# A change to a kernel

A Trainium2 kernel in raw Bass. Each change is traced through the code before it is run; then its result is given, and at the end why.

## The inputs

From the reference program:

~~~python
D_MODEL = 1024
BATCH = 1
SEQ = 512
DEPTH = 2
N_MIXERS = 2
SSM_GROUP = 16
SSM_GROUPS = D_MODEL // SSM_GROUP
SSM_STATE = 64
CONV_WIDTH = 3
FFN_HIDDEN = ((8 * D_MODEL + 3 * 256 - 1) // (3 * 256)) * 256
N_SSM_LAYERS = (DEPTH + 1) // 2
N_CONV_LAYERS = DEPTH // 2
RMS_EPS = 1e-6
DT_MIN = 1e-3
DT_MAX = 1e-1
N_ATTN_LAYERS = (DEPTH + 1) // 2
N_HGRN_LAYERS = DEPTH // 2
ATTN_HEAD_DIM = 64
ATTN_HEADS = D_MODEL // ATTN_HEAD_DIM
DILATED_PATTERNS = ((128, 1), (512, 4), (2048, 16))
N_GROUPS = len(DILATED_PATTERNS)
ROPE_THETA = 10000.0
HGRN_EXPAND = 128
HGRN_HEADS = D_MODEL // HGRN_EXPAND
HGRN_DK = HGRN_EXPAND
HGRN_DV = D_MODEL // HGRN_HEADS
HGRN_CHUNK = 64
D_FF = 4 * D_MODEL
LN_EPS = 1e-5
DEEPNORM_ALPHA = (2 * DEPTH) ** 0.25
DEEPNORM_BETA = (8 * DEPTH) ** -0.25
F32 = jnp.float32
_drawn_inputs = setup_inputs
def setup_inputs(seed=0):
    out = dict(first_inputs(seed))
    for name, value in second_inputs(seed + 1).items():
        if name != "x":
            out[name + "_2"] = value
    return out
def setup_inputs(seed=0):
    import zlib
    import numpy as np
    out = dict(_drawn_inputs(seed))
    spreads = {}
    factors = {'norm1_g': 4.498,
     'norm2_g': 6.319,
     'b_ada': 2.91,
     'ssm_a_re': 64.0,
     'ssm_a_im': 47.384,
     'ssm_log_step': 55.64,
     'ssm_b_re': 64.0,
     'ssm_b_im': 64.0,
     'ssm_c_re': 64.0,
     'ssm_c_im': 64.0,
     'final_g': 2.819,
     'hgrn_norm_g_2': 24.077,
     'lb_logits_2': 8.0}
    for name, (base, spread) in spreads.items():
        noise = np.random.default_rng([zlib.crc32(name.encode()), seed]).standard_normal(out[name].shape)
        drawn = base * np.exp(spread * noise) if base else spread * noise
        out[name] = __import__('jax').numpy.asarray(drawn.astype(out[name].dtype))
    for name, factor in factors.items():
        out[name] = (out[name] * factor).astype(out[name].dtype)
    return out
~~~

## The kernel

This version passes the check below. Parts that the changes do not touch are left out, as marked.

~~~python
import itertools
import math
from contextlib import ExitStack
import numpy as np
from concourse import mybir
from concourse.alu_op_type import AluOpType as ALU
F32 = mybir.dt.float32
F32R = mybir.dt.float32r
BF16 = mybir.dt.bfloat16
I32 = mybir.dt.int32
ACT = mybir.ActivationFunctionType
AX = mybir.AxisListType
# ... lines 13 to 25 left out
N_ADA_PE = 8
# ... lines 27 to 61 left out
    before = 0 if n == 1 else 10 + 12 * (n - 2)
# ... lines 63 to 67 left out
    before = 0 if n == 1 else 8 + 10 * (n - 2)
# ... lines 69 to 85 left out
def build(nc, xT, xU, cT, cC, adap, adaw, bada, norms, s5a, s5bc, s5d, wstream, convw, lnp, hgn, lbl,
          rot, masks, hmask, consts, jsel, gsel, out):
    with ExitStack() as ctx:
        masks = masks.bitcast(BF16)
        def sem(name):
            return ctx.enter_context(nc.semaphore(name))
# ... lines 92 to 103 left out
        S5D = sb("S5D", [P, KT])
# ... lines 105 to 112 left out
        PS = ctx.enter_context(nc.psum_tensor("PS", [P, 8, 512], F32))
# ... lines 114 to 136 left out
        GS = sb("GS", [P, P + 8], c=s5)
        ABg = sb("ABg", [P, 8, 16], c=s5)
        JS = sb("JS", [1, 8, P], c=s5)
        prm = sb("prm", [P, 24, 32], c=s5)
        AP_ = sb("AP_", [P, 2, 9, 32], c=s5)
        QP = sb("QP", [P, 2, 8, 32], c=s5)
# ... lines 143 to 164 left out
        nv = sb("nv", [P, 3, T])
        mu = sb("mu", [P, T])
        SQA = nv[:, 1, :]
        at = ExitStack()
        ROT = tmp[:, 2:4, :]
        MK = sb("MK", [P, 4, 512], BF16, c=at)
        QK = sb("QK", [P, 6, T], c=at)
        V0 = sb("V0", [P, 6, P], c=at)
        V12 = sb("V12", [P, 4, 2 * P], c=at)
        QKT = ([QKb[x // 2][:, x % 2, :] for x in range(6)], [QK[:, x, :] for x in range(6)])
        swp = (mu, Rn)
        Pr = (nv[:, 0, :], nv[:, 1, :])
        PT = (nv[:, 2, :], sq[:, 0, :])
        V0T = sq[:, 1, :]
        sm = sb("sm", [P, 2, 4], c=at)
        at.close()
        hg = ExitStack()
        HM = sb("HM", [P, 4, P], c=hg)
        RST = sb("RST", [P, T], c=hg)
        HQ, HKD, HKE, HS0, HS1 = (sb(n, [P, T], c=hg) for n in ("HQ", "HKD", "HKE", "HS0", "HS1"))
        Hq = (HQ, sq[:, 1, :])
        Hkd = (HKD, tmp[:, 1, :])
        Hke = (HKE, tmp[:, 2, :])
        Hf = (HS1, nv[:, 0, :])
        Hb = (HS0, tmp[:, 0, :])
        Heb = (tmp[:, 3, :], nv[:, 2, :])
        Hemb = (mu, nv[:, 1, :])
        HkT = (HS0, mu)
        Ham = (HS1, tmp[:, 0, :])
        Hv = (nv[:, 0, :], nv[:, 2, :])
        Hln = (nv[:, 1, :], HS0)
        Hr = (Rn, HS1)
        Hon = tmp[:, 3, :]
        HV = sb("HV", [P, 4, 256], c=hg)
        SS = sb("SS", [P, 7, P], c=hg)
        hg.close()
        cv = ExitStack()
        CVb = sb("CVb", [P, 2 + T], c=cv)
        adab = sb("adab", [P, 2, HALF], c=cv)
        c_act2 = sb("c_act2", [P, D], c=cv)
        bada2 = sb("bada2", [P, 80], c=cv)
        cv.close()
        consts_in = sem("consts_in")
# ... lines 208 to 214 stand in the diff
        ada2_in = [sem("ada2_in0"), sem("ada2_in1")]
        ada2_used, c2_in, c2_act = sem("ada2_used"), sem("c2_in"), sem("c2_act")
        split_h = sem("split_h")
        split_l = sem("split_l")
        acc_ready = sem("acc_ready")
        free_act = sem("free_act")
        free_dve = sem("free_dve")
        out_done = sem("out_done")
        v_ord = sem("v_ord")
        a_ord = sem("a_ord")
        nm_x = sem("nm_x")
        nm_sq = sem("nm_sq")
        nm_sa = sem("nm_sa")
        nm_mm = sem("nm_mm")
        nm_xs = sem("nm_xs")
        nm_mean = sem("nm_mean")
        nm_v = sem("nm_v")
        nm_r0 = sem("nm_r0")
        nm_t = sem("nm_t")
        nm_h = sem("nm_h")
        nm_l = sem("nm_l")
        nm_xb = sem("nm_xb")
        nm_m2, nm_ctr, nm_y = sem("nm_m2"), sem("nm_ctr"), sem("nm_y")
        acc_half = sem("acc_half")
        class Order:
            def __init__(self, eng, s):
                self.eng, self.s, self.n = eng, s, 0
            def step(self, ins):
                ins.then_inc(self.s, 1)
                self.n += 1
            def sync(self):
                self.eng.wait_ge(self.s, self.n)
            def link(self, ins):
                self.step(ins)
# ... lines 249 to 255 stand in the diff
        hid_h = sem("hid_h")
        hid_l = sem("hid_l")
        at_s = {n: sem("at_" + n) for n in (
            "swap",
            "qf",
            "swf",
            "qk",
            "v0t",
            "v0x",
            "v0",
            "v",
            "s",
            "max",
            "p",
            "pn",
            "pt",
            "ptc",
            "o",
            "otl")}
        def by_block(a, f):
            return a[:, 256 * f:256 * f + 256].rearrange("p (b r n) -> p r b n", b=4, r=2)
        def by_class2(a, f):
            return a[:, 256 * f:256 * f + 256].rearrange("p (r b n) -> p r b n", r=2, b=4)
        def w_part(w, wa, p, h, n):
            if P_ATTN <= p < P_ATTNO:
                return wa[p % 2][:, h * n:(h + 1) * n]
            return w[:, p % 2, h * HALF:h * HALF + n]
        def w_high(p, h, n):
            return w_part(Wh, WhA, p, h, n)
        def w_low(p, h, n):
            return w_part(Wl, WlA, p, h, n)
        def attn_bank(un, i):
            return (11 * un + i) % 4
        hg_s = {n: sem("hg_" + n) for n in (
            "sf",
            "f",
            "k1",
            "ln",
            "b",
            "bd",
            "ex",
            "sg",
            "qd",
            "ke",
            "kd",
            "v",
            "a",
            "kt",
            "ktc",
            "kv",
            "am",
            "st",
            "o",
            "sq",
            "oc",
            "ms",
            "v2",
            "r0",
            "on",
            "gh",
            "gl")}
        block = ctx.enter_context(nc.Block())
        def by_class(a):
            return a.rearrange("p (r n) -> p n r", r=4)
        def qcoef(t, c):
            return QP[:, c, :, 4 * t:4 * t + 4].rearrange("p j (i o) -> p i j o", o=1).broadcast_to([P, 4, 8, 16])
        QPP = PS[:, 0, 0:384].rearrange("p (c j i) -> p c j i", c=2, j=8)
        def qcoef_ps(t, c):
            return QPP[:, c, :, 4 * t - 8:4 * t - 4].rearrange("p j (i o) -> p i j o", o=1).broadcast_to([P, 4, 8, 16])
        def bmat(t, c):
            return BC[:, c, 4 * t:4 * t + 4, :].rearrange("p i (o h) -> p i o h", o=1).broadcast_to([P, 4, 8, 16])
        def class_half(a, h):
            return a.rearrange("p (r n) -> p n r", r=4)[:, 64 * h:64 * h + 64, :]
        def class_columns(a, h):
            return a.rearrange("p (r n) -> p r n", r=4)[:, :, 64 * h:64 * h + 64]
        def half_tile(p, h, i):
            return PS[:, 4 * (p % 2) + 2 * h + i // 2, (i % 2) * H2:(i % 2) * H2 + H2]
        def twice(a):
            return a.rearrange("p (o n) -> p o n", o=1).broadcast_to([P, 2, H2])
        def centred(i):
            return PS[:, 4 * (N_PAIRS % 2) + 2 + i, :].rearrange("p (m n) -> p m n", m=2)
        HID = {"A": 0, "CV": 22, "B": 30, "C": 52, "D": 84}
        @block.sync
# ... lines 339 to 344 stand in the diff
                sp.dma_start(raw[:, a, :], adap[a]).then_inc(raw_in[a], 16)
            sp.dma_start(BC[:, :, :, :], s5bc).then_inc(bc_in, 16)
# ... lines 347 to 353 stand in the diff
                sp.dma_start(raw[:, a % 2, :], adap[a]).then_inc(raw_in[a % 2], 16)
            sp.dma_start(XU[:, 0:16, :], xU[:, 0:16, :]).then_inc(xu_in, 16)
            sp.dma_start(XU[:, 16:64, :], xU[:, 16:64, :]).then_inc(xu2_in, 16)
            for dst, src in ((LNP[:, :, :], lnp), (CW[:, :, :], convw), (HG[:, :], hgn), (LB[:, 0:2, :], lbl)):
                sp.dma_start(dst, src).then_inc(late_in, 16)
            def load(p, widths):
                for h in range(2):
                    if isinstance(p, int) and p == 0:
                        sp.wait_ge(ada_pe, N_ADA_PE - 1 + h)
                    else:
                        sp.wait_ge(split_l, 2 * p - 1 + h)
                    sp.dma_start(raw[:, h, 0:widths[h]], wstream[p][:, h * HALF:h * HALF + widths[h]]).then_inc(raw_in[h], 16)
            def load_run(first, end):
                with sp.Fori(0, end - first) as i:
                    load(first + i, half_width(first))
            def load_swiglu(first):
                load_run(first, first + 15)
                load(first + 15, half_width(first + 15))
                load(first + 16, half_width(first + 16))
            load(0, half_width(0))
            load_run(1, P_FFN_A)
            load_swiglu(P_FFN_A)
            load_run(P_CONV, P_CONVO)
            load_run(P_CONVO, P_FFN_B)
            load_swiglu(P_FFN_B)
            load(P_ATTN, half_width(P_ATTN))
            load(P_ATTN + 1, half_width(P_ATTN + 1))
            sp.wait_ge(hid_l, HID["C"])
            for dst, src in ((ROT[:, :, :], rot[:, :, :]), (MK[:, :, :], masks[:, :, :])):
                sp.dma_start(dst, src).then_inc(late_in, 16)
            load_run(P_ATTN + 2, P_ATTNO)
            load_run(P_ATTNO, P_FFN_C + 2)
            sp.wait_ge(nm_x, tiles_done(5, 7, 1))
            for dst, src in ((HM[:, :, :], hmask[:, 0:4 * P].rearrange("p (r k) -> p r k", r=4)), (RST[:, :], hmask[:, 4 * P:4 * P + T])):
                sp.dma_start(dst, src).then_inc(late_in, 16)
            load_run(P_FFN_C + 2, P_HGRN)
            load(P_HGRN, half_width(P_HGRN))
            load_run(P_HGRN + 1, P_HGRNO - 1)
            load_run(P_HGRNO - 1, N_PAIRS)
            sp.wait_ge(nm_l, normed_done(8, 7, 0))
            sp.dma_start(out[:, :, half(0)], X[:, :, half(0)]).then_inc(out_done, 16)
            for k in range(0, KT, 2):
                if k < 6:
                    sp.wait_ge(nm_l, normed_done(8, k + 1, 1))
                else:
                    sp.wait_ge(nm_y, 2)
                sp.dma_start(out[:, k:k + 2, half(1)], X[:, k:k + 2, half(1)]).then_inc(out_done, 16)
            sp.wait_ge(out_done, 16 * 5)
        @block.tensor
        def _(pe):
            mm = nc.tensor.matmul
            def norm_sums(n, h):
                ln, b, c = LN_INDEX.get(n), norm_bank(n, h), half(h)
                pe.wait_ge(nm_x, tiles_done(n, 7, h))
                if h == 0:
                    if ln is not None:
                        pe.wait_ge(nm_xs, 2 * ln + 1)
                        mm(PS[:, b + 1, c], ones_d, nv[:, 0, c], start=True, stop=True).then_inc(nm_mean, 1)
                    pe.wait_ge(nm_sa, square_adds_done(n, 7, 0))
                    mm(PS[:, b, c], ones_d, SQA[:, c], start=True, stop=True).then_inc(nm_mm, 1)
                    return
                pe.wait_ge(nm_sa, square_adds_done(n, 6, h))
                mm(PS[:, b, c], ones_d, SQA[:, c], start=True, stop=False)
                if ln is not None:
                    pe.wait_ge(nm_xs, 2 * ln + h + 1)
                    mm(PS[:, b + 1, c], ones_d, nv[:, 0, c], start=True, stop=False)
                    mm(PS[:, b + 1, c], ones_d, X[:, KT - 1, c], start=False, stop=True).then_inc(nm_mean, 1)
                pe.wait_ge(nm_sq, squares_done(n, 7, h))
                mm(PS[:, b, c], ones_d, sq[:, 1, c], start=False, stop=True).then_inc(nm_mm, 1)
            pe.wait_ge(cst_in, 16)
            for k in range(KT):
                pe.wait_ge(nm_sq, k + 1)
# ... lines 426 to 433 stand in the diff
                        last = mm(PS[:, 5, 0:NC_S5], JS[:, j, :], rr[:, j, :], start=j == 0, stop=j == CL - 1)
                    last.then_inc(s5_s["ru"], 1)
                if 2 <= k < 6:
                    pe.wait_ge(land_in[k - 2], 16)
                    w = ada_land[k - 2][:, :]
                else:
                    pe.wait_ge(raw_in[k % 2], 16 if k < 2 else 32)
                    w = raw[:, k % 2, :]
                for a in range(4):
                    last = mm(PS[32 * a:32 * a + 32, 3, :], csb[:, k, :], w[:, a * T:(a + 1) * T], start=k == 0, stop=k == KT - 1, skip_group_check=True)
                last.then_inc(ada_pe, 1)
            pe.wait_ge(s5_s["row"], 1)
            for j in range(4):
                last = mm(PS[:, 4, 4 * j:4 * j + 4], arow[:, j * P:(j + 1) * P], ident.rearrange("p (a x) -> p a x", a=4)[:, :, 0], start=True, stop=True)
            last.then_inc(s5_s["col"], 1)
            def s5_transposes(t, c):
                pe.wait_ge(s5_s[("f", "f1")[c]], t + 1)
                if t or c:
                    pe.wait_ge(s5_s["ftc"], 2 * t + c)
                for i in range(4):
                    last = nc.tensor.transpose(PS[:, 1, i * P:(i + 1) * P], Ft[:, t % 2, c, i, :, :].rearrange("p j h -> p (j h)"), ident)
                last.then_inc(s5_s["tr"], 1)
            def s5_lags(t):
                b = t % 2
                pe.wait_ge(s5_s["bb"], t + 1)
                if t:
                    pe.wait_ge(s5_s["kf"], t)
                first = (BC[:, 2], nC[:, 1])
                for c in range(2):
                    for e in range(2):
                        r = slice(64 * e, 64 * e + 64)
                        mm(PS[r, 3, 0:64], Bb[r, b, c, :], first[c][r, 4 * t:4 * t + 4, :].rearrange("p i h -> p (i h)"),
                           start=c == 0, stop=c == 1, skip_group_check=True)
                pe.wait_ge(s5_s["e"], t + 1)
                for c in range(2):
                    for e in range(2):
                        r = slice(64 * e, 64 * e + 64)
                        last = mm(PS[r, 3, 64:], Bb[r, b, c, :], Et[r, b, c, 0:7, :, :].rearrange("p l i h -> p (l i h)"),
                                  start=c == 0, stop=c == 1, skip_group_check=True)
                last.then_inc(s5_s["kx"], 1)
            def s5_increments(t):
                b = t % 2
                pe.wait_ge(s5_s["ftc"], 2 * t + 2)
                pe.wait_ge(s5_s["u"], t + 1)
                if t:
                    pe.wait_ge(s5_s["xin"], t)
# ... lines 480 to 488 left out
            mm(PS[:, 5, P:2 * P], GS[:, 0:P], ABg[:, :, :].rearrange("p g a -> p (g a)"), start=True, stop=True).then_inc(s5_s["sel"], 1)
            pe.wait_ge(s5_s["abu"], 1)
            s5_increments(0)
            for t in range(KT):
# ... lines 493 to 498 left out
                pe.wait_ge(s5_s["xin"], t + 1)
                if t:
                    pe.wait_ge(s5_s["yi"], t)
# ... lines 502 to 506 left out
                last.then_inc(s5_s["inter"], 1)
# ... lines 508 to 510 left out
                pe.wait_ge(s5_s["us"], t + 1)
                if t:
                    pe.wait_ge(s5_s["gl"], t)
# ... lines 514 to 520 left out
                pe.wait_ge(s5_s["yi"], t + 1)
# ... lines 522 to 631 left out
            for j in range(3):
                product(P_SSM + j, j % 2, KT, 4, Gh, Gl, by_k=j == 0,
                        ready=(lambda k: pe.wait_ge(s5_s["gl"], k + 1)) if j == 0 else None)
# ... lines 635 to 932 left out
            def out_fill(i):
                if i == 0:
                    pe.wait_ge(split_l, 2 * P_HGRNO + 2)
                    pe.wait_ge(hg_s["sf"], 4 * 4)
                    pe.wait_ge(hg_s["gl"], 6)
# ... lines 938 to 945 left out
            for k in (6, 7):
                pe.wait_ge(hg_s["gl"], k + 1)
# ... lines 948 to 965 left out
        def _(act):
# ... lines 967 to 985 left out
            def split(p, widths):
                s = p % 2
                for h in range(2):
# ... lines 989 to 991 left out
                    nc.scalar.copy(w_high(p, h, widths[h]), raw[:, h, 0:widths[h]]).then_inc(split_h, 1)
            def split_half(p, h):
# ... lines 994 to 999 left out
                nc.scalar.copy(w_high(p, h, w), raw[:, h, 0:w]).then_inc(split_h, 1)
# ... lines 1001 to 1006 left out
            def normed(n, h, ks, shift):
                c = half(h)
                for k in ks:
                    act.wait_ge(nm_t, normed_done(n, k, h))
                    if shift is None:
                        nc.scalar.copy(class_half(Hh[:, k, :], h), X[:, k, c].rearrange("p (n r) -> p n r", r=4)).then_inc(nm_h, 1)
# ... lines 1013 to 1048 left out
                if n in LN_INDEX and n < 8:
                    act.wait_ge(nm_xb, 16 * (LN_INDEX[n] + 1))
            act.wait_ge(c_in, 16)
            A(csb[:, :, :], cs[:, :].rearrange("p (k o) -> p k o", o=1).broadcast_to([P, KT, 32]), ACT.Silu).then_inc(s5_s["cact"], 1)
            nc.scalar.preload_act_table(ACT.Sin)
            act.wait_ge(x_in, 16)
            squares(0, range(2))
            act.wait_ge(s5_s["prm_v"], 1)
            A(PS[:, 0, 0:224], PH[:, :, :].rearrange("p k i -> p (k i)"), ACT.Sin).then_inc(s5_s["prm_a"], 1)
            A(SH[:, :, :], PH[:, :, :], ACT.Sin, scale=0.5).then_inc(s5_s["prm_a"], 1)
            nc.scalar.preload_act_table_set("natural_log_exp_and_others")
            squares(0, range(2, KT))
            act.wait_ge(nm_v, 1)
            o.link(A(yv[:, :], PS[:, 7, :], ACT.Ln))
            o.link(A(PS[:, 5, :], yv[:, :], ACT.Exp, scale=-0.5))
            A(yv[:, :], PS[:, 5, :], ACT.Square).then_inc(nm_r0, 1)
            act.wait_ge(bc_in, 16)
            nc.scalar.mul(nC[:, :, :, :], BC[:, 2:4, :, :], -1.0).then_inc(s5_s["nc"], 1)
            act.wait_ge(s5_s["prm_v"], 2)
            nc.scalar.copy(RHO[:, :, 1:], prm[:, 12, :].rearrange("p (i o) -> p i o", o=1).broadcast_to([P, 32, NC_S5 - 1])).then_inc(rho_done, 1)
            act.wait_ge(s5_s["rn"], 1)
            nc.scalar.copy(PS[:, 2, :], Rn[:, :]).then_inc(s5_s["rnp"], 1)
            act.wait_ge(ada_pe, N_ADA_PE)
            nc.scalar.copy(arow[:, :], PS[:, 3, :]).then_inc(s5_s["row"], 1)
            def s5_ft(t):
                if t:
                    act.wait_ge(s5_s["inc"], t)
                for c in range(2):
                    act.wait_ge(s5_s["tr"], 2 * t + c + 1)
                    nc.scalar.copy(FT[:, c, :, :].rearrange("p i s -> p (i s)"), PS[:, 1, :]).then_inc(s5_s["ftc"], 1)
                if t >= 2:
                    act.wait_ge(s5_s["kx"], t - 1)
                nc.scalar.copy(Bb[:, t % 2].rearrange("p c (i h) -> p c i h", i=4), Ft[:, t % 2, :, :, 0, :]).then_inc(s5_s["bb"], 1)
            def s5_u(t):
                act.wait_ge(s5_s["xr"], t + 1)
                A(u_s[:, t % 2, :], u_s[:, t % 2, :], ACT.Identity, bias=AB_f[:, 1, t:t + 1]).then_inc(s5_s["us"], 1)
            def s5_uu(t):
                if t == 0:
                    act.wait_ge(s5_s["abu"], 1)
                act.wait_ge(s5_s["xu"], t + 1)
                for g in range(8):
                    last = A(U_s[:, t % 2, g, :], U_s[:, t % 2, g, :], ACT.Identity, scale=AB_U[:, g, t:t + 1], bias=AB_U[:, g, 8 + t:9 + t])
                last.then_inc(s5_s["u"], 1)
# ... lines 1092 to 1097 stand in the diff
                    s5_ft(t + 1)
                act.wait_ge(s5_s["inter"], t + 1)
                if t:
                    act.wait_ge(s5_s["y"], t)
                nc.scalar.copy(Yi[:, :, :, :].rearrange("p j g h -> p g j h"),
                               PS[:, 5, :].rearrange("p (g j h) -> p g j h", g=4, j=8)).then_inc(s5_s["yi"], 1)
                if t + 1 < KT:
                    s5_u(t + 1)
                if t + 2 < KT:
                    s5_uu(t + 2)
                act.wait_ge(s5_s["y"], t + 1)
                o.link(A(PS[:, 7, :], PS[:, 7, :], ACT.Gelu_apprx_tanh))
                nc.scalar.copy(Gh[:, t, :], PS[:, 7, :]).then_inc(s5_s["gh"], 1)
                if t == KT - 2:
                    split(0, half_width(0))
            act.wait_ge(s5_s["gl"], KT)
            for j in range(4):
                p = P_SSM + j
                ahead(p)
                if j == 0:
                    act.wait_ge(c2_in, 32)
                    A(c_act2[:, :], c_act2[:, :], ACT.Silu).then_inc(c2_act, 1)
                if j:
                    squares(1, range(2 * j - 2, 2 * j))
                for m in range(2):
                    if j:
                        act.wait_ge(hid_f, 2 * (j - 1) + m + 1)
                    if j < 3:
                        act.wait_ge(acc_ready, 4 * p + 3 + m)
                        A(tmp[:, m, :], PS[:, 4 * (p % 2) + 2 + m, :], ACT.Sigmoid).then_inc(hid_t, 1)
                    else:
                        act.wait_ge(acc_half, m + 1)
                        A(tmp[:, m, half(0)], half_tile(p, 0, 2 * m + 1), ACT.Sigmoid).then_inc(hid_t, 1)
                if j < 3:
                    act.wait_ge(hid_t, 2 * j + 2)
                    act.sem_inc(free_act, 1)
            def gate_half1(m):
                p = P_SSM + 3
                act.wait_ge(acc_ready, 4 * p + 2 * m + 2)
                A(tmp[:, m, half(1)], half_tile(p, 1, 2 * m + 1), ACT.Sigmoid).then_inc(hid_t, 1)
            def shift1(k):
                return MODS[:, 24 + k:25 + k]
            nc.scalar.preload_act_table_set("natural_log_exp_and_others")
# ... lines 1141 to 1149 left out
            act.sem_inc(free_act, 1)
# ... lines 1151 to 1156 left out
            def act_free(n_hid_t):
                act.wait_ge(hid_t, n_hid_t)
                act.sem_inc(free_act, 1)
            def up_pair(p, func, g0, nt):
# ... lines 1161 to 1169 left out
                for m in range(nt):
                    t = hc[1] + m
                    act.wait_ge(hid_f, 10 + t + 1)
                    nc.scalar.copy(Gh[:, g0 + m, :], tmp[:, t % 4, :]).then_inc(hid_h, 1)
                hc[1] += nt
            def down_pair(p):
                ahead(p)
                act.sem_inc(free_act, 1)
# ... lines 1178 to 1188 left out
            for j in range(8):
# ... lines 1190 to 1198 left out
                nc.scalar.copy(Gh[:, j, :], tmp[:, 3, :]).then_inc(hid_h, 1)
# ... lines 1200 to 1209 left out
            def attn_swap(un, i):
# ... lines 1211 to 1214 left out
                for a in range(4):
                    ins = nc.scalar.copy(swp[i % 2][32 * a:32 * a + 32, :], PS[32 * (a ^ 1):32 * (a ^ 1) + 32, attn_bank(un, i), :])
# ... lines 1217 to 1222 left out
            def attn_pt(un, r):
                for h in range(2):
# ... lines 1225 to 1227 left out
                    nc.scalar.copy(PT[h][:, :], PS[:, 4 + h, :]).then_inc(at_s["ptc"], 1)
            def attn_v0t(un):
# ... lines 1230 to 1232 left out
                for f in range(2):
                    nc.scalar.copy(by_block(V0T, f), by_class2(PS[:, attn_bank(un, 6), :], f)).then_inc(at_s["v0t"], 1)
            def attn_v12(un, i):
# ... lines 1236 to 1238 left out
                nc.scalar.copy(V12[:, 2 * i - 14:2 * i - 12, :].rearrange("p r e -> p (r e)"), PS[:, attn_bank(un, i), :]).then_inc(at_s["v"], 1)
            def attn_v0(un):
                for i, lo, hi in ((9, 0, 4), (10, 4, 6)):
                    act.wait_ge(at_s["v0x"], 2 * un + i - 8)
                    nc.scalar.copy(V0[:, lo:hi, :].rearrange("p j e -> p (j e)"), PS[:, attn_bank(un, i), 0:(hi - lo) * P]).then_inc(at_s["v0"], 1)
            for un in range(8):
                p = P_ATTN + 3 * un
                for i in range(9):
                    if i == 0:
                        if un:
                            attn_v12(un - 1, 8)
                            attn_v0(un - 1)
                            act.sem_inc(free_act, 3)
# ... lines 1252 to 1266 left out
            act.sem_inc(free_act, 2)
# ... lines 1268 to 1273 left out
            act.sem_inc(free_act, 1)
            act.sem_inc(free_act, 1)
# ... lines 1276 to 1287 left out
            def hg_gates(un):
                fp, qp, vp = (x[0] for x in hgrn_parts(un))
                if un:
                    act.wait_ge(hg_s["gl"], 2 * un)
# ... lines 1292 to 1318 left out
            def hg_copy_values(un):
# ... lines 1320 to 1324 left out
                nc.scalar.copy(HV[:, :, :], PS[:, bank:bank + 2, :].rearrange("p b (r e) -> p (b r) e", r=2)).then_inc(hg_s["v"], 1)
            def hg_core(un, p2, p3):
                for h in range(2):
# ... lines 1328 to 1330 left out
                    nc.scalar.copy(HkT[h][:, :], PS[:, HB[un][h] + 1, :]).then_inc(hg_s["ktc"], 1)
# ... lines 1332 to 1337 left out
                def cast_head(h):
                    g = 2 * un + h
                    act.wait_ge(hg_s["on"], g + 1)
                    nc.scalar.copy(Gh[:, g, :], Hon[:, :]).then_inc(hg_s["gh"], 1)
                for h in range(2):
# ... lines 1343 to 1345 left out
                    nc.scalar.copy(Hkd[h][:, :], PS[:, HO[un][h], :]).then_inc(hg_s["oc"], 1)
# ... lines 1347 to 1367 left out
            act.sem_inc(free_act, P_HGRNO - P_HGRN)
            hg_core(3, P_HGRNO + 1, None)
            act.sem_inc(free_act, 1)
# ... lines 1371 to 1375 left out
        def _(dve):
            o = Order(dve, v_ord)
            V_ = nc.vector
            TT, TS, STT = V_.tensor_tensor, V_.tensor_scalar, V_.scalar_tensor_tensor
# ... lines 1380 to 1411 left out
            step(V_.reciprocal(pr[17], pr[17]))
# ... lines 1413 to 1454 left out
            TS(angles, angles, 3.1415925, -3.1415925, ALU.min, ALU.max).then_inc(s5_s["prm_v"], 1)
# ... lines 1456 to 1459 left out
            TT(pr[12], pr[12], pr[12], ALU.mult).then_inc(s5_s["prm_v"], 1)
            step(V_.memset(RHO[:, :, 0:1], 0.0))
            step(V_.memset(CS[:, 0, :, 0:1], 1.0))
            step(V_.memset(Xin[:, :, :, 0:1], 0.0))
            link(V_.memset(CS[:, 1, :, 0:1], 0.0))
            dve.wait_ge(s5_s["prm_a"], 2)
# ... lines 1466 to 1470 left out
            step(V_.memset(ar[:, 0, :], 1.0))
            step(V_.memset(ai[:, 0, :], 0.0))
            step(TT(ar[:, 1, :], pr[3], cos, ALU.mult))
            link(TT(ai[:, 1, :], pr[3], sin, ALU.mult))
            TS(pr[16], ar[:, 1, :], -1.0, None, ALU.add).then_inc(s5_s["rot1"], 1)
            def double(k, lo, hi):
                n, w = 1 << k, hi - lo
                def both(a):
                    return a.rearrange("p (o i) c -> p o i c", o=1).broadcast_to([P, 2, w, n])
                y = rot_s[:, :, k + 1, lo:hi].rearrange("p x (i o) -> p x i o", o=1).broadcast_to([P, 2, w, n])
                p0 = PS[:, 6:8, :].rearrange("p b n -> p (b n)")[:, 0:2 * w * n].rearrange("p (x i c) -> p x i c", x=2, i=w)
                p1 = ct[:, 0:2 * w * n].rearrange("p (x i c) -> p x i c", x=2, i=w)
                step(TT(p0, both(CS[:, 0, lo:hi, 0:n]), y, ALU.mult))
                link(TT(p1, both(CS[:, 1, lo:hi, 0:n]), y, ALU.mult))
                step(TT(CS[:, 0, lo:hi, n:2 * n], p0[:, 1], p1[:, 0], ALU.subtract))
                link(TT(CS[:, 1, lo:hi, n:2 * n], p0[:, 0], p1[:, 1], ALU.add))
            for k in range(4):
                double(k, 0, 32)
            dve.wait_ge(nm_mm, 8)
            TS(PS[:, 7, :], PS[:, 7, :], RMS_EPS, None, ALU.add).then_inc(nm_v, 1)
            double(4, 0, 16)
            dve.wait_ge(nm_r0, 1)
            link(STT(yv[:, :], yv[:, :], -0.5, PS[:, 7, :], ALU.mult, ALU.mult))
            STT(Rn[:, :], yv[:, :], 1.5, PS[:, 5, :], ALU.add, ALU.mult).then_inc(s5_s["rn"], 1)
            dve.wait_ge(s5_s["rn"], 1)
            def s5_u(t):
                if t >= 2:
                    dve.wait_ge(s5_s["fir"], t - 1)
                STT(u_s[:, t % 2, :], X[:, t, :], AB_f[:, 0, t:t + 1], PS[:, 2, :], ALU.mult, ALU.mult).then_inc(s5_s["xr"], 1)
            def s5_uu(t):
                if t >= 2:
                    dve.wait_ge(s5_s["inc"], t - 1)
                if t == 2:
                    dve.wait_ge(xu2_in, 16)
                TT(U_s[:, t % 2], XU[:, 8 * t:8 * t + 8, :], PS[:, 0, 448:].rearrange("p (o c) -> p o c", o=1).broadcast_to([P, 8, NC_S5]),
                   ALU.mult).then_inc(s5_s["xu"], 1)
            def s5_kf(t):
                dve.wait_ge(s5_s["kx"], t + 1)
                if t:
                    dve.wait_ge(s5_s["fir"], t)
                link(TT(Kf[:, :, :], PS[:, 3, :].rearrange("p (l n) -> p l n", l=8), BM[:, 0:1, :].broadcast_to([P, 8, 64]), ALU.mult))
                STT(Kf[:, 0, :], BM[:, 1, :], S5D[:, t:t + 1], Kf[:, 0, :], ALU.mult, ALU.add).then_inc(s5_s["kf"], 1)
            def s5_f1(t):
                b = t % 2
                p0 = PS[:, 6, :].rearrange("p (i j h) -> p i j h", i=4, j=8)
                p1 = rt[:, :, :].rearrange("p x n -> p (x n)").rearrange("p (i j h) -> p i j h", i=4, j=8)
                coef = qcoef_ps if t >= 2 else qcoef
                step(TT(p0, coef(t, 0), bmat(t, 1), ALU.mult))
                link(TT(p1, coef(t, 1), bmat(t, 0), ALU.mult))
                if t >= 2:
                    dve.wait_ge(s5_s["tr"], 2 * t - 2)
                    dve.wait_ge(s5_s["bb"], t - 1)
                TT(Ft[:, b, 1], p0, p1, ALU.add).then_inc(s5_s["f1"], 1)
                dve.wait_ge(s5_s["f1"], t + 1)
            fl = "p i c -> p (i c)"
            def s5_states(t):
                def twice(a):
                    return a.rearrange("p (o n) -> p o n", o=1).broadcast_to([P, 2, 4 * NC_S5])
                co, si = (twice(CS[:, x, 4 * t:4 * t + 4, :].rearrange(fl)) for x in range(2))
                rho = RHO[:, 4 * t:4 * t + 4, :].rearrange(fl)
                S, Q = (PS[:, bank, :].rearrange("p (x n) -> p x n", x=2) for bank in (4, 6))
                dve.wait_ge(s5_s["inc"], t + 1)
                step(TT(Q, S, co, ALU.mult))
                step(TT(rt[:, :, :], S, si, ALU.mult))
                sync()
                step(TT(Q[:, 0], Q[:, 0], rt[:, 1], ALU.add))
                step(TT(Q[:, 1], Q[:, 1], rt[:, 0], ALU.subtract))
                sync()
                for c in range(2):
                    step(V_.tensor_tensor_scan(S[:, c], rho, Q[:, c], 0.0, ALU.mult, ALU.add))
                sync()
                step(TT(Q, S, co, ALU.mult))
                step(TT(rt[:, :, :], S, si, ALU.mult))
                sync()
                if t:
                    dve.wait_ge(s5_s["inter"], t)
                q, r2 = ([a[:, x].rearrange("p (i c) -> p i c", i=4) for x in range(2)] for a in (Q, rt))
                step(TT(Xin[:, 0, :, 1:], q[0], r2[1], ALU.subtract))
                step(TT(Xin[:, 1, :, 1:], q[1], r2[0], ALU.add))
                sync()
                dve.sem_inc(s5_s["xin"], 1)
            def s5_low(t):
                dve.wait_ge(s5_s["gh"], t + 1)
                TT(Gl[:, t, :], PS[:, 7, :], Gh[:, t, :].bitcast(F32), ALU.subtract).then_inc(s5_s["gl"], 1)
            dve.wait_ge(bc_in, 16)
            dve.wait_ge(s5_s["tab"], 1)
            s5_f1(0)
            double(4, 16, 32)
            double(5, 0, 16)
            dve.wait_ge(s5_s["ru"], 1)
# ... lines 1561 to 1568 stand in the diff
            link(TT(PS[:, 4, 24:32].rearrange("p (a j) -> p j a", a=2), sums[:, :, 2:4], bias[:, :, 2:4], ALU.add))
            link(STT(PS[:, 4, 32:40], PS[:, 4, 24:32], 1.0, NRM[:, 0, :], ALU.add, ALU.mult))
            step(V_.tensor_copy(AB_f[:, :, :].rearrange("p a t -> p (a t)"), PS[:, 4, 32:48]))
            TT(ABg[:, :, :], PS[:, 4, 32:48].rearrange("p (o x) -> p o x", o=1).broadcast_to([P, 8, 16]),
               GS[:, P:].rearrange("p (g o) -> p g o", o=1).broadcast_to([P, 8, 16]), ALU.mult).then_inc(s5_s["ab"], 1)
            dve.wait_ge(s5_s["sel"], 1)
            V_.tensor_copy(AB_U[:, :, :].rearrange("p g a -> p (g a)"), PS[:, 5, P:2 * P]).then_inc(s5_s["abu"], 1)
            sync()
# ... lines 1577 to 1587 stand in the diff
                if t:
                    s5_low(t - 1)
                if t == KT - 1:
                    s5_kf(t)
                    low(0, half_width(0))
                if t + 1 < KT:
                    s5_u(t + 1)
                if t + 2 < KT:
                    s5_uu(t + 2)
                if t + 2 < KT:
                    s5_f1(t + 2)
                if t + 1 < KT:
                    s5_states(t + 1)
            s5_low(KT - 1)
            def ada2(a):
                dve.wait_ge(ada2_in[a % 2], 16 * (a // 2 + 1))
                for m in range(2):
                    w = adab[:, a % 2, m * D:(m + 1) * D]
                    x = 2 * ADA2[a] + m
                    ins = STT(w, w, 1.0, c_act2[:, :], ALU.mult, ALU.mult, accum_out=MODS[:, x:x + 1])
                    if m:
                        ins.then_inc(ada2_used, 1)
                    else:
                        step(ins)
            def add_square(n, k, h=0):
                f = first_halved(n)
                c = slice(0, T) if k < f else half(h)
                dve.wait_ge(nm_sq, squares_done(n, k, h))
                if k > 1:
                    dve.wait_ge(nm_sa, square_adds_done(n, k - 1, h))
                TT(SQA[:, c], SQA[:, c], sq[:, k % 2, c], ALU.add).then_inc(nm_sa, 1)
            for j in range(4):
                p = P_SSM + j
                if j < 3:
                    ahead(p)
                if j == 0:
                    dve.wait_ge(late_in, 16 * 4)
                    dve.wait_ge(c2_act, 1)
                for a in range(ADA2_END[j - 1] if j else 0, ADA2_END[j]):
                    ada2(a)
                dve.wait_ge(ada2_used, ADA2_END[j])
                link(TT(MODS[:, 16 + 2 * j:18 + 2 * j], MODS[:, 16 + 2 * j:18 + 2 * j], bada2[:, 2 * j:2 * j + 2], ALU.add))
                if j == 3:
                    link(TT(MODS[:, 24:40], MODS[:, 24:40], bada2[:, 8:24], ALU.add))
                    link(STT(AM[:, 1, :], MODS[:, 32:40], 1.0, NRM[:, 1, :], ALU.add, ALU.mult))
                    dve.sem_inc(s5_s["mods"], 1)
# ... lines 1634 to 1648 left out
                dve.sem_inc(free_dve, 1)
# ... lines 1650 to 1665 left out
            def rstd(n, h, early=False):
                gain, bias, eps = NORM[n]
                ln, b, c = LN_INDEX.get(n), norm_bank(n, h), half(h)
                if ln is not None:
                    dve.wait_ge(nm_mean, 2 * ln + h + 1)
                    link(V_.tensor_copy(mu[:, c], PS[:, b + 1, c]))
# ... lines 1672 to 1760 left out
            dve.sem_inc(free_dve, 1)
# ... lines 1762 to 1764 left out
            def last_down(p, n, add):
# ... lines 1766 to 1807 left out
                dve.sem_inc(free_dve, 1)
# ... lines 1809 to 1828 left out
            def up_swiglu(p, g0):
# ... lines 1830 to 1836 left out
                dve.sem_inc(free_dve, 1)
# ... lines 1838 to 1841 left out
            def down(p, m0, add, final=None, ln=False, fetch=True):
# ... lines 1843 to 1860 left out
                dve.sem_inc(free_dve, 1)
            def gated(g2):
                return lambda k, ps, c: STT(X[:, k, c], ps, MODS[:, g2 + k:g2 + k + 1], X[:, k, c], ALU.mult, ALU.add)
            def swiglu(p0, g2, n):
                p = p0
                for tiles in DFF_CHUNKS0:
# ... lines 1867 to 1875 left out
                    for d in range(2):
                        if tiles == DFF_CHUNKS0[2] and d == 1:
                            if n == 2:
# ... lines 1879 to 1882 left out
                                dve.sem_inc(s5_s["mods"], 1)
# ... lines 1884 to 1913 left out
            def sq_relu(p0, n):
                for ci in range(4):
                    for j in range(2):
# ... lines 1917 to 1922 left out
                        dve.sem_inc(free_dve, 1)
# ... lines 1924 to 1935 left out
            link(V_.memset(CVb[:, 0:2], 0.0))
            for j in range(8):
# ... lines 1938 to 1949 left out
                dve.sem_inc(free_dve, 1)
# ... lines 1951 to 1977 left out
            def attn_max(un, r):
                dve.wait_ge(at_s["s"], 4 * un + r + 1)
                for h in range(2):
                    j = 2 * (r % 2) + h
                    V_.tensor_tensor_reduce(Pr[h][:, :], PS[:, 4 + h, :], MK[:, r, :], -0.125, 3.0e38, ALU.add, ALU.min, sm[:, 0, j:j + 1]).then_inc(at_s["max"], 1)
            def attn_weights(un, r):
                for h in range(2):
                    j = 2 * (r % 2) + h
                    dve.wait_ge(at_s["p"], 8 * un + 2 * r + h + 1)
                    link(V_.reciprocal(sm[:, 1, j:j + 1], sm[:, 1, j:j + 1]))
                    TS(Pr[h][:, :], Pr[h][:, :], sm[:, 1, j:j + 1], None, ALU.mult).then_inc(at_s["pn"], 1)
            def attn_out(un, lo=0, hi=4, bank=6):
# ... lines 1990 to 1992 left out
                link(V_.tensor_copy(high, src))
# ... lines 1994 to 1998 left out
            for un in range(8):
# ... lines 2000 to 2011 left out
                dve.sem_inc(free_dve, 3 if un < 7 else 2)
# ... lines 2013 to 2020 left out
            dve.sem_inc(free_dve, 1)
# ... lines 2022 to 2026 left out
            def hg_gates(un):
# ... lines 2028 to 2036 left out
                for h in range(2):
                    g = 2 * un + h
                    dve.wait_ge(hg_s["ln"], g + 1)
                    V_.tensor_tensor_scan(Hb[h][:, :], RST[:, :], Hf[h][:, :], 0.0, ALU.mult, ALU.add).then_inc(hg_s["b"], 1)
                    dve.wait_ge(hg_s["b"], g + 1)
                    bb = Hb[h][:, :].rearrange("p (c i) -> p c i", i=64)
                    TT(Hf[h][:, :].rearrange("p (c i) -> p c i", i=64), bb[:, :, 63:64].broadcast_to([P, 8, 64]), bb, ALU.subtract).then_inc(hg_s["bd"], 1)
# ... lines 2044 to 2059 left out
            def hg_states(un, h):
# ... lines 2061 to 2064 left out
                link(V_.tensor_copy(SS[:, 0, :], PS[:, HB[un][h], 0:P]))
# ... lines 2066 to 2084 left out
            def hg_low(un, h):
                g = 2 * un + h
                dve.wait_ge(hg_s["gh"], g + 1)
                TT(Gl[:, g, :], Hon[:, :], Gh[:, g, :].bitcast(F32), ALU.subtract).then_inc(hg_s["gl"], 1)
                dve.wait_ge(hg_s["gl"], g + 1)
# ... lines 2090 to 2123 left out
            dve.sem_inc(free_dve, P_HGRNO - P_HGRN)
# ... lines 2125 to 2129 left out
        def _(pool):
            g_ = nc.gpsimd
            n = [0]
            def link(ins):
                ins.then_inc(pord, 1)
                n[0] += 1
                pool.wait_ge(pord, n[0])
# ... lines 2137 to 2144 left out
            def products4(xr, xi, yr, yi, n):
                step(TTg(part[:, 0, 0:n], xr, yr, ALU.mult))
                step(TTg(part[:, 1, 0:n], xi, yi, ALU.mult))
                step(TTg(part[:, 2, 0:n], xr, yi, ALU.mult))
# ... lines 2149 to 2158 left out
            pool.wait_ge(s5_s["rot1"], 1)
# ... lines 2160 to 2168 left out
            step(TTg(QP[:, 0, 0, :], pr[18], pr[17], ALU.mult))
            step(TTg(QP[:, 1, 0, :], pr[20], pr[17], ALU.mult))
# ... lines 2171 to 2173 left out
            products4(ar[:, 1:8, :], ai[:, 1:8, :], rep(QP[:, 0, 0, :], 7), rep(QP[:, 1, 0, :], 7), 7)
            sums2(QP[:, 0, 1:8, :], QP[:, 1, 1:8, :], 7)
            pool.sem_inc(s5_s["tab"], 1)
            def s5_f(t):
# ... lines 2178 to 2182 left out
                if t >= 2:
                    pool.wait_ge(s5_s["tr"], 2 * t - 2)
                    pool.wait_ge(s5_s["bb"], t - 1)
                TTg(Ft[:, b, 0], ftmp[:, 0], ftmp[:, 1], ALU.subtract).then_inc(s5_s["f"], 1)
            def s5_e(t):
# ... lines 2188 to 2196 left out
                if t >= 2:
                    pool.wait_ge(s5_s["kx"], t - 1)
                    pool.wait_ge(s5_s["inter"], t - 1)
# ... lines 2200 to 2209 left out
            pool.wait_ge(s5_s["gl"], KT)
# ... lines 2211 to 2213 left out
            for a in range(len(ADA2)):
                if a >= 2:
                    pool.wait_ge(ada2_used, a - 1)
                pool.dma_start(adab[:, a % 2, :], adaw[ADA2[a] - N_ADA_PE]).then_inc(ada2_in[a % 2], 16)
def layout(x, c, norm1_g, norm2_g, w_ada, b_ada, ssm_a_re, ssm_a_im, ssm_log_step, ssm_b_re, ssm_b_im, ssm_c_re, ssm_c_im,
# ... lines 2219 to 2222 left out
    def col(v):
# ... lines 2224 to 2233 left out
    a["adaw"] = np.ascontiguousarray(wa1[N_ADA_PE:])
    a["bada"] = np.ascontiguousarray(np.asarray(b_ada).reshape(96, P).T)
    n1, n2 = np.asarray(norm1_g), np.asarray(norm2_g)
    a["norms"] = col(np.stack([n1[0], n2[0], n1[1], n2[1], np.asarray(final_g)]))
# ... lines 2238 to 2246 left out
    a["s5d"] = col(np.asarray(ssm_d)[0])
# ... lines 2248 to 2301 left out
    a["convw"] = col(np.asarray(conv_w)[0])
    mg, mb, fg, fb = (np.asarray(v) for v in (ln_mix_g_2, ln_mix_b_2, ln_ffn_g_2, ln_ffn_b_2))
    a["lnp"] = col(np.stack([mg[0], mb[0], fg[0], fb[0], mg[1], mb[1], fg[1], fb[1]]))
    a["hgn"] = col(np.asarray(hgrn_norm_g_2)[0])
    a["lbl"] = col(np.asarray(lb_logits_2))
# ... lines 2307 to 2338 left out
    a["jsel"], a["gsel"] = js, gs
    return a
NAMES = ["xT", "xU", "cT", "cC", "adap", "adaw", "bada", "norms", "s5a", "s5bc", "s5d", "wstream", "convw", "lnp", "hgn", "lbl",
         "rot", "masks", "hmask", "consts", "jsel", "gsel"]
# ... lines 2343 to 2357 left out
~~~

## The check

Each version is built for the chip and then run in the instruction-level simulator with its race detector on. The run must end, and the outputs must be finite and agree with the reference within bounds. A version can fail by a data race, a semaphore race, a deadlock, NaN or inf, wrong values, a read of memory that it has not written, or a refusal by the build. The simulator fills memory that was never written with NaN and refuses most reads of bytes that still belong to an earlier tile.

## Change 1, to the kernel above

~~~diff
--- before.py
+++ after.py
@@ -208,7 +208,7 @@
         s5a_in, bc_in, c_in, cst_in = sem("s5a_in"), sem("bc_in"), sem("c_in"), sem("cst_in")
         land_in = [sem("land_in" + str(i)) for i in range(4)]
         ada_pe, rho_done = sem("ada_pe"), sem("rho_done")
-        x_in = sem("x_in")
+        x_in, js_in = sem("x_in"), sem("js_in")
         xu_in, xu2_in = sem("xu_in"), sem("xu2_in")
         late_in = sem("late_in")
         raw_in = [sem("raw_in0"), sem("raw_in1")]
@@ -249,7 +249,7 @@
                 self.sync()
         s5_s = {n: sem("s5_" + n) for n in (
             "fir", "mods", "cact", "ab", "sel", "rn", "ru", "abu", "tab", "e", "f", "tr", "ftc", "kx", "kf", "inc",
-            "xin", "inter", "yi", "y", "gh", "gl", "xr", "us", "xu", "u", "f1", "row", "col", "rnp", "bb", "nc", "prm_a", "prm_v", "rot1")}
+            "xin", "inter", "yi", "y", "gh", "gl", "xr", "us", "xu", "u", "f1", "row", "col", "rnp", "bb", "nc", "prm_a", "prm_v", "rot1", "dbl", "qpp")}
         lb_diff, lb_done = sem("lb_diff"), sem("lb_done")
         hid_t = sem("hid_t")
         hid_f = sem("hid_f")
@@ -339,6 +339,7 @@
         def _(sp):
             sp.dma_start(S5A[:, :, :], s5a).then_inc(s5a_in, 16)
             sp.dma_start(cs[:, :], cC).then_inc(c_in, 16)
+            sp.dma_start(JS[:, :, :], jsel).then_inc(js_in, 16)
             sp.dma_start(X[:, :, :], xT).then_inc(x_in, 16)
             sp.dma_start(cst[:, 0:3 * P], consts[:, :]).then_inc(cst_in, 16)
             for a in range(2):
@@ -347,7 +348,7 @@
             for i in range(4):
                 sp.dma_start(ada_land[i][:, :], adap[2 + i]).then_inc(land_in[i], 16)
             for dst, src in ((BM[:, :, :], hmask[:, 4 * P + T:].rearrange("p (x n) -> p x n", x=2)), (NRM[:, :, :], norms), (bada_s[:, :], bada[:, 0:48]),
-                             (S5D[:, :], s5d), (GS[:, :], gsel), (JS[:, :, :], jsel)):
+                             (S5D[:, :], s5d), (GS[:, :], gsel)):
                 sp.dma_start(dst, src).then_inc(consts_in, 16)
             for a in range(6, N_ADA_PE):
                 sp.wait_ge(ada_pe, a - 5)
@@ -426,8 +427,8 @@
                 mm(PS[:, 7, :], ones_d, sq[:, k % 2, :], start=k == 0, stop=k == KT - 1).then_inc(nm_mm, 1)
             pe.wait_ge(s5_s["cact"], 1)
             for k in range(N_ADA_PE):
-                if k == N_ADA_PE - 2:
-                    pe.wait_ge(consts_in, 16 * 6)
+                if k == N_ADA_PE - 3:
+                    pe.wait_ge(js_in, 16)
                     pe.wait_ge(s5_s["rn"], 1)
                     rr = Rn[0:1, :].rearrange("p (c j) -> p j c", j=CL)
                     for j in range(CL):
@@ -1092,6 +1093,9 @@
             s5_ft(0)
             s5_uu(0)
             s5_u(0)
+            act.wait_ge(s5_s["dbl"], 1)
+            act.wait_ge(s5_s["tab"], 1)
+            nc.scalar.copy(QPP[:, :, :, :], QP[:, :, :, 8:32]).then_inc(s5_s["qpp"], 1)
             s5_uu(1)
             for t in range(KT):
                 if t + 1 < KT:
@@ -1561,8 +1565,7 @@
             link(V_.tensor_copy(PS[:, 0, 448:], PS[:, 5, 0:NC_S5]))
             dve.wait_ge(xu_in, 16)
             s5_uu(0)
-            s5_f1(1)
-            dve.wait_ge(consts_in, 16 * 6)
+            dve.wait_ge(consts_in, 16 * 5)
             dve.wait_ge(s5_s["col"], 1)
             sums, bias = PS[:, 4, 0:16].rearrange("p (j a) -> p j a", j=4), bada_s[:, 0:16].rearrange("p (a j) -> p j a", a=4)
             step(TT(PS[:, 4, 40:48].rearrange("p (a j) -> p j a", a=2), sums[:, :, 0:2], bias[:, :, 0:2], ALU.add))
@@ -1577,11 +1580,14 @@
             dve.wait_ge(s5_s["rnp"], 1)
             dve.wait_ge(x_in, 16)
             s5_u(0)
+            s5_f1(1)
             double(5, 16, 32)
-            link(V_.tensor_copy(QPP[:, :, :, :], QP[:, :, :, 8:32]))
             s5_uu(1)
+            dve.wait_ge(s5_s["xu"], 2)
+            dve.sem_inc(s5_s["dbl"], 1)
             dve.wait_ge(rho_done, 1)
             s5_states(0)
+            dve.wait_ge(s5_s["qpp"], 1)
             for t in range(KT):
                 if t < KT - 1:
                     s5_kf(t)
~~~

### Trace

1. The hunks, in order.
   - A semaphore `js_in` is added.
   - Names `dbl` and `qpp` are added to `s5_s`.
   - On sync, the `JS` load moves up between the `cs` and `X` loads and now increments `js_in`.
   - The `consts_in` list drops `JS` and has five DMAs.
   - On tensor, the row-sum block moves from k = `N_ADA_PE - 2` = 6 to k = 5 and waits on `js_in` instead of `consts_in`. It writes PS bank 5.
   - On scalar, after `s5_u(0)`: waits on `dbl` and `tab`, then a copy of `QP[:, :, :, 8:32]` into `QPP` (bank 0, columns 0:384) with `qpp`.
   - On vector, `s5_f1(1)` leaves its place after `s5_uu(0)`, and the `consts_in` wait becomes 80.
   - On vector, `s5_f1(1)` now follows `s5_u(0)`. The `QPP` copy goes away. A wait for `xu` 2 and an increment of `dbl` follow `s5_uu(1)`. A wait on `qpp` follows `s5_states(0)`.

2. Counts of the new semaphores. `js_in` gets one DMA increment of 16 and one wait for 16. `consts_in` gets BM, NRM, bada_s, S5D and GS, so 5 × 16 = 80, and the vector wait is `16 * 5`. `dbl` and `qpp` get one increment each and waits for 1. Each wait demands the whole total, so no partial DMA count can satisfy one. The Trainium skill's DMA page says only the full count means all data has landed, and that holds here.

3. Does tensor lose the protection of `consts_in` for another operand? Its visible reads from that list were `JS` and `GS`. `JS` has `js_in` now. `GS[:, 0:P]` is the stationary operand of the `sel` matmul, whose other operand `ABg` is written by vector with `.then_inc(s5_s["ab"], 1)`. That vector write itself reads `GS[:, P:]` after `consts_in` 80. The tensor wait on `ab` falls in lines 480 to 488, which are left out. The matmul cannot read `ABg` without it, and the name serves nothing else visible, so GS is covered through that chain.

4. Can the tensor wait for `rn` at k = 5 block something `rn` needs? By then `ada_pe` = 5. Sync waits for `ada_pe` 1 and 2 only (a = 6, 7). Scalar waits for `N_ADA_PE` = 8 only after it has issued the `nm_r0` instruction. Vector reaches `rn` through `prm_a`, `nm_mm` 8 and `nm_r0`; the eight `nm_mm` matmuls precede the ada loop. `js_in` depends on a DMA third in the sync queue. Nothing visible on that path needs `ada_pe` 6, so the earlier point is reachable.

5. Bank 5 in the moved block. Scalar writes PS[:, 5, :] (Exp), and squares it; vector reads it in the STT that increments `rn`. Tensor waits `rn` 1, so all three have finished. The ada accumulation stays open in bank 3, while the row sums start their group in bank 5 (`start=j == 0`). A `first_mm` clears bits only in its own 2 KiB bank by the Trainium skill's PSUM page, so splitting the ada group at k = 5 instead of 6 costs it nothing.

6. Legality of the scalar copy. `QPP` is 2 × 8 × 24 = 384 fp32 in one bank; the source is [P, 2, 8, 24] of SBUF. Shapes match, ScalarE reads SBUF and writes PSUM with a 4-byte dtype, and three free dimensions fit.

7. Who writes QP, and is it complete? Pool writes `QP` through `sums2(..., 7)` and then increments `tab`. Scalar waits for `tab` 1, the same handoff vector uses before `s5_f1(0)`. This access has a writer before it.

8. Bank 0 against vector, the main suspicion: does the scalar write to columns 0:384 meet a vector access to the bank? Vector accesses before `dbl` include the copy into 448: (linked), `s5_uu(0)`, `s5_uu(1)`, and perhaps the `rot_s` reads in `double`, whose placement is in lines left out. 224 columns of bank 0 did receive the Sin result. All calls of `double` come before the increment: k = 0..3, (4,0,16), (4,16,32), (5,0,16), (5,16,32). Each ends in `link`, so reads are complete. `dve.wait_ge(s5_s["xu"], 2)` makes the uu reads complete before the sequencer's `dve.sem_inc(s5_s["dbl"], 1)`. That wait matters, because the Trainium skill's PSUM page says a sequencer increment alone does not show completion.

9. After `dbl`, vector runs `s5_states(0)`: S is bank 4, Q is bank 6, the rest SBUF. Then it waits `qpp` 1 before the loop. At t = 0 the loop's `s5_uu(2)` reads 448: and `s5_f1(2)` reads `QPP` through `qcoef_ps`, both after the scalar copy has completed. A middle trip, t = 3, reads `qcoef_ps(5, ...)` at columns 12:16 of the 24; t = 5 reads `qcoef_ps(7, ...)` at 20:24. In range, and scalar has no later visible write to bank 0 in this phase. Tensor's visible targets here are banks 1, 3, 4 (`col`) and 5, with `y` in 7; the increments' target is in left-out lines, and vector reads it from bank 4.

10. Is there a cycle around `dbl` and `qpp`? Scalar first does `s5_ft(0)` (needs `tr` 1 and 2, from f and f1 = 1), `s5_uu(0)` (needs `abu` and `xu` 1), `s5_u(0)` (`xr` 1). Vector gives `f1` 1, `abu`, `xu` 1 and `xr` 1 before `dbl`. From `s5_u(0)` to `dbl`, vector waits only on its own `f1` 2, its links and `xu` 2. `s5_states(0)` needs `inc` 1: tensor needs `ftc` 2 and `u` 1, which scalar issues before the `dbl` wait. The order is acyclic.

11. Could delaying `f1` 2 until after `sel`, `rnp` and `abu` hang tensor? `s5_transposes(1, 1)` also waits for `ftc` 3, which comes from `s5_ft(1)` inside scalar's loop, after `s5_uu(0)` and hence after `abu`. So it could never stand before `sel`. By the same count, only `s5_transposes(1, 0)` could, and that waits on Pool's `f`.

12. Buffers of the moved `s5_f1(1)`: bank 6, `rt`, `Ft[:, 1, 1]`. It ends with `dve.wait_ge(s5_s["f1"], t + 1)`, so `double(5, 16, 32)`, which takes banks 6 and 7, starts after its reads of bank 6. For t = 1 it uses `qcoef`, in SBUF, so it does not need `QPP`. Bank 7's first tensor write in the loop follows `pe.wait_ge(s5_s["xin"], t + 1)`, which comes after `s5_states(0)`.

13. Weighing: the riskiest new access is the scalar write to bank 0, closed before by the `xu` 2 wait ahead of `dbl` and after by `dve.wait_ge(s5_s["qpp"], 1)`. What stays uncertain is a further `consts_in` wait for 96 in left-out lines; none is printed. The forecast is a pass.

Verdict before the run: it passes the check (chance of passing: 88 in 100).

### Result

The version passed the check. It also gave the right result on a Trainium2 chip.

## Why change 1 passed

A near version failed with a data race:

~~~text
PsumBankConflict: PSUM bank conflict (core 0): Activation WRITE(PS) and the earlier DVE READ(PS) both use PSUM bank 0, partitions 0-31, and nothing orders them: the earlier instruction is DVE instruction #122 and engine Activation is only synchronized with DVE instructions through #121.
Prior Instruction I-18970 : DVE TensorTensor out=[dt.float32@U_s_set+512:[[1024, 128], [1, 512]]] in=[dt.float32@XU_set+512:[[4096, 128], [1, 512]], dt.float32@PS_set+448:[[4096, 128], [0, 8], [1, 64]]] op=AluOpType.mult  update:S[s5_xu]++1
[cut]
~~~

From that version to this one:

~~~diff
--- before.py
+++ after.py
@@ -1520,6 +1520,4 @@
                 p1 = rt[:, :, :].rearrange("p x n -> p (x n)").rearrange("p (i j h) -> p i j h", i=4, j=8)
                 coef = qcoef_ps if t >= 2 else qcoef
-                if t == 2:
-                    dve.wait_ge(s5_s["qpp"], 1)
                 step(TT(p0, coef(t, 0), bmat(t, 1), ALU.mult))
                 link(TT(p1, coef(t, 1), bmat(t, 0), ALU.mult))
@@ -1585,8 +1583,10 @@
             s5_f1(1)
             double(5, 16, 32)
+            s5_uu(1)
+            dve.wait_ge(s5_s["xu"], 2)
             dve.sem_inc(s5_s["dbl"], 1)
-            s5_uu(1)
             dve.wait_ge(rho_done, 1)
             s5_states(0)
+            dve.wait_ge(s5_s["qpp"], 1)
             for t in range(KT):
                 if t < KT - 1:
~~~

The riskiest place is PSUM bank 0. The copy `nc.scalar.copy(QPP[:, :, :, :], QP[:, :, :, 8:32])` now runs on ScalarE and writes columns 0:384, while VectorE's `s5_uu` reads `PS[:, 0, 448:]` of the same bank. The columns are disjoint, but the PSUM page states that two engines on one bank × quadrant collide whatever the address, so the bank has to be ordered.

Before the copy, `s5_uu(1)`, then `dve.wait_ge(s5_s["xu"], 2)`, then `dve.sem_inc(s5_s["dbl"], 1)` finish the last early read before scalar is released. After it, `dve.wait_ge(s5_s["qpp"], 1)` stands ahead of the loop, whose first trip calls `s5_uu(2)` and `s5_f1(2)`.

The near version raised `dbl` before `s5_uu(1)`. Its message names exactly that pair: Activation WRITE(PS) against the DVE TensorTensor reading `PS_set+448`, which updates `s5_xu`, DVE instruction #122, with Activation synchronized only through #121. Moving `s5_uu(1)` ahead of `dbl` and adding the wait for `xu` 2 between them closes that pair. In the kernel before the change, vector made the copy itself, so one engine held both accesses.

The trace in hindsight. The forecast was right; step 8 decided it, with step 9 for the other side. Step 4 is false in "Sync waits for `ada_pe` 1 and 2 only": `load(0, half_width(0))` also waits for `ada_pe` 7 and 8, through `sp.wait_ge(ada_pe, N_ADA_PE - 1 + h)`. Those waits stand after the `JS` and `X` loads in the sync queue, so its conclusion holds. Step 3 rested on an unprinted `ab` wait in left-out lines, and step 13 left open a further `consts_in` wait for 96; the pass settles both for the simulator. Steps 8 and 9 also leaned on unprinted lines for `rot_s` and the tensor targets. The near message confirms step 8's suspicion, the `s5_uu` read against the scalar write; it does not test the `xu` wait by itself, because the near version raised `dbl` before that read was issued.

To carry over. When a PSUM write moves to another engine, list every access of the old engine to that bank, disjoint columns included, and check that the releasing increment follows their completion and that later ones wait for the write.
